# A change to a kernel

A Trainium2 kernel in raw Bass. Each change is traced through the code before it is run; then its result is given, and at the end why.

## The inputs

From the reference program:

~~~python
D_MODEL = 1024
BATCH = 1
SEQ = 256
DEPTH = 1
DEC_BATCH = 8
DEC_SEQ = 16
PAST_LEN = 512
CHUNK = 64
DK_A = 128
DV_A = 128
H_A = (D_MODEL // 2) // DV_A
QK_A = H_A * DK_A
V_A = H_A * DV_A
QKV_A = 2 * QK_A + V_A
CONV_W = 4
N_B = 64
H_B = (D_MODEL // 2) // N_B
D_B = H_B * N_B
W_LORA = 64
A_LORA = 64
G_LORA = 128
SHIFT_W = 3 * D_B + W_LORA + A_LORA + G_LORA
OFF_ALPHA = QKV_A
OFF_BETA = OFF_ALPHA + H_A
OFF_Z = OFF_BETA + H_A
OFF_RWKV = OFF_Z + V_A
OFF_MERGE = OFF_RWKV + SHIFT_W
IN_W = OFF_MERGE + 2 * D_MODEL
N_EXPERTS = 64
TOP_K = 8
N_GROUPS = 8
TOPK_GROUPS = 4
D_EXPERT = 256
D_SHARED = 256
ROUTED_SCALE = 2.5
DN_ALPHA = (2 * DEPTH) ** 0.25
DN_BETA = (8 * DEPTH) ** -0.25
LN_EPS = 1e-5
GN_EPS = 64e-5
RMS_EPS = 1e-6
kernel_name = 'hybrid_gdn_rwkv7_moe_stream_step'
~~~

The reference program's inputs, by name, type and shape:

~~~text
x_prompt: float32 [1, 256, 1024]
x_sample: float32 [8, 16, 1024]
c_prompt: float32 [1, 1024]
c_sample: float32 [8, 1024]
state_gdn_conv: float32 [1, 8, 3, 1536]
state_gdn: float32 [1, 8, 4, 128, 128]
state_rwkv_shift: float32 [1, 8, 1, 1792]
state_rwkv: float32 [1, 8, 8, 64, 64]
w_ada: float32 [1, 1024, 6144]
b_ada: float32 [1, 6144]
w_in: float32 [1, 1024, 5896]
conv_w: float32 [1, 4, 1536]
a_log: float32 [1, 4]
dt_bias: float32 [1, 4]
gdn_norm_w: float32 [1, 128]
mu_shift: float32 [1, 1792]
w0: float32 [1, 512]
w2: float32 [1, 64, 512]
a0: float32 [1, 512]
a2: float32 [1, 64, 512]
g2: float32 [1, 128, 512]
k_k: float32 [1, 512]
k_a: float32 [1, 512]
r_k: float32 [1, 8, 64]
lnx_g: float32 [1, 512]
lnx_b: float32 [1, 512]
p_a: float32 [1, 512, 1024]
p_b: float32 [1, 512, 1024]
w_o: float32 [1, 1024, 1024]
ln1_g: float32 [1, 1024]
ln1_b: float32 [1, 1024]
router_w: float32 [1, 1024, 64]
router_bias: float32 [1, 64]
we_gate: float32 [1, 64, 1024, 256]
we_up: float32 [1, 64, 1024, 256]
we_down: float32 [1, 64, 256, 1024]
ws_gate: float32 [1, 1024, 256]
ws_up: float32 [1, 1024, 256]
ws_down: float32 [1, 256, 1024]
ln2_g: float32 [1, 1024]
ln2_b: float32 [1, 1024]
~~~

## The kernel

This version passes the check below. Parts that the changes do not touch are left out, as marked.

~~~python
import concourse.bass as bass
from concourse import mybir
from contextlib import ExitStack
F32 = mybir.dt.float32
I32 = mybir.dt.int32
ALU = mybir.AluOpType
ACT = mybir.ActivationFunctionType
AX = mybir.AxisListType
P = 128
D = 1024
KC = D // P
SEQ = 256
NSEQ, LS = 8, 16
TILES = 3
T = TILES * P
HA = 4
HB, NB = 8, 64
# ... lines 18 to 20 left out
QB = QKV // P
SHIFT_W = 3 * DB + 64 + 64 + 128
RB = SHIFT_W // P
OFF_ALPHA = QKV
OFF_Z = QKV + 2 * HA
OFF_RWKV = OFF_Z + HA * P
OFF_MERGE = OFF_RWKV + SHIFT_W
# ... lines 28 to 33 left out
QW = 3 + SEQ + NSEQ * (LS + 3)
RW = 1 + SEQ + NSEQ * (LS + 1)
# ... lines 36 to 38 left out
RING = 3
# ... lines 40 to 44 left out
def hybrid_kernel(nc, x_prompt, x_sample, c_prompt, c_sample, state_gdn_conv, state_gdn,
# ... lines 46 to 51 left out
    with ctx:
# ... lines 53 to 55 left out
        def S(name):
            if name not in sems:
                sems[name] = ctx.enter_context(nc.semaphore(name))
            return sems[name]
# ... lines 60 to 68 left out
        def flat(t, n, off=0):
            names = "abcd"[:len(t.shape) - 1]
            ap = t[tuple([slice(None)] * len(t.shape))]
            if len(names) > 1:
                ap = ap.rearrange(f"p {' '.join(names)} -> p ({' '.join(names)})")
            return ap[:, off:off + n]
        ident = sb("ident", [P, P])
# ... lines 76 to 83 left out
        req_rows = sb("req_rows", [9, 2, P])
# ... lines 85 to 90 left out
        hT = sb("hT", [P, KC, T])
        cT = sb("cT", [P, KC, 9])
        modT = sb("modT", [P, 48, 9])
        qkv = sb("qkv", [P, QB, QW])
        rwp = sb("rwp", [P, RB, RW])
        zs = sb("zs", [P, TILES, DB])
        gate = sb("gate", [P, TILES, DB])
        ring = sb("ring", [P, RING, KC, 512])
# ... lines 99 to 111 left out
        NT = sb("NT", [P, 512])
        aT = sb("aT", [P, 512])
        MT = sb("MT", [P, HB, 512])
        inv = sb("inv", [P, 4, 3, 512])
        X, XT, T1, NL = inv[:, 0], inv[:, 1], inv[:, 2], inv[:, 3]
        xs = sb("xs", [P, TILES, D])
        states = sb("states", [P, 1024])
        Sg = states[:, 0:512]
# ... lines 120 to 128 left out
        h_rows = nc.dram_tensor("h_rows", [T, D], F32).ap()
        y_rows = nc.dram_tensor("y_rows", [T * N_ACT, D], F32).ap()
        c_sb = flat(gate, D)[0:9, :]
        mod_part = flat(MT, RING * 512, 1024)[0:105, :].rearrange("p (u n) -> p u n", u=RING)
# ... lines 133 to 148 left out
        DT = flat(xs, 512)
        Vt, R, vn, Kd, Ot = [flat(xs, 512, 512 * i) for i in range(1, 6)]
        gb = Ot
        vt, F3t, F4t, Zp, W1n, sp = [flat(xs, 512, 512 * i) for i in range(6)]
        Ss = flat(ring, 4096).rearrange("p (s h v) -> p s h v", s=NSEQ, h=HA)
        Zs = flat(ring, 4096, 4096).rearrange("p (s b v) -> p s b v", s=NSEQ, b=PAIRS)
        Zraw = flat(ring, 4096, 8192).rearrange("p (s b v) -> p s b v", s=NSEQ, b=PAIRS)
        sm = flat(ring, 4096, 8192).rearrange("p (a w s c) -> p a w s c", a=2, w=2, s=NSEQ)
        zout = flat(MT, 512)
        head_rows = NT[0:8, :]
        len_rows = flat(MT, T, 1792 + T)[0:8, :]
# ... lines 160 to 171 stand in the diff
        wd_ring = flat(inv, 6144).rearrange("p (a k n) -> p a k n", a=3, k=2)
        h2_tok = flat(MT, 3 * D).rearrange("p (t n) -> p t n", t=3)
        xt = flat(MT, 2 * D).rearrange("p (a n) -> p a n", a=2)
        hgT = flat(MT, 2 * D, 2 * D).rearrange("p (a k c) -> p a k c", a=2, k=KC)
        obuf = [flat(zs, D), flat(gate, D)]
        sil = flat(zs, 2 * DE, D).rearrange("p (a n) -> p a n", a=2)
        act_t = flat(gate, 2 * DE, D).rearrange("p (a n) -> p a n", a=2)
        actT = flat(rwp, 2 * DE, 4672).rearrange("p (a n) -> p a n", a=2)
        onehot = flat(qkv, 2 * TILES * P, 4096).rearrange("p (a t c) -> p a t c", a=2, t=TILES)
# ... lines 181 to 186 left out
        chosen = flat(aT, TILES * NE).rearrange("p (t e) -> p t e", t=TILES)
        y_sh = flat(F13, 3 * D).rearrange("p (t n) -> p t n", t=TILES)
        y_in = flat(ring, 3 * 4096).rearrange("p (a j n) -> p a j n", a=3, j=4)
# ... lines 190 to 195 stand in the diff
            return (6 if h % 2 == 0 else 2) + j
        def seqs(ap, n=LS):
            return ap.rearrange("p (s t) -> p s t", s=NSEQ)
        def tok(t):
            return slice(t * P, (t + 1) * P)
        def col(c):
            return par[:, c:c + 1]
        w_in_v = w_in[0].rearrange("(k p) n -> p k n", p=P)
        w_ada_v = w_ada[0].rearrange("(k p) n -> p k n", p=P)
# ... lines 205 to 213 stand in the diff
            for u in range(ROUND):
                task(0, u)
            with eng.Fori(1, full) as i:
# ... lines 217 to 226 left out
        def done(pre, name, k=0):
            shared = {"gu": 32, "wd": 16}.get(name, 0) if k == 0 else 0
# ... lines 229 to 238 left out
        def _(pool):
# ... lines 240 to 248 left out
            fill(ident[:, :], 0.0)
            where(ident[:, :], [[-1, P]], 0, 1, ALU.not_equal, 1.0)
            fill(flat(MT, RING * 512, 1024), 0.0)
# ... lines 252 to 299 left out
            pool.wait_ge(S("proj_mm"), NP_MG)
            pool.wait_ge(S("ab_mm"), 1)
            st.do(pool.memset(flat(ring, 4096, 8192), 0.0), "zraw_clear")
            for q in range(3):
                for l in range(LEVELS[q]):
                    for g in range(3):
# ... lines 306 to 308 left out
                        if l == 0 and g > 0:
                            pool.wait_ge(S("rw_mat"), HB * q + 4 * g)
# ... lines 311 to 314 left out
                        src = NT[:, :] if g == 0 else MT[:, 4 * (g - 1):4 * g, 0:P]
                        if g == 0:
                            src = src.rearrange("p (h i) -> p h i", h=4)
# ... lines 318 to 361 left out
        def _(sp_):
            def load(dst, src, name):
                sp_.dma_start(dst, src).then_inc(S(name), 16)
# ... lines 365 to 372 left out
            for b in range(QB):
                load(past_q[24 * (b % 4):24 * (b % 4 + 1), b // 4, :],
                     state_gdn_conv[0, :, :, tok(b)].rearrange("s w c -> (s w) c"), "past_in")
            with sp_.Fori(1, N_ADA // RING) as i:
                for u in range(RING):
                    sp_.wait_ge(S("ada_mm"), (i - 1) * RING + u + 1)
                    sp_.dma_start(ring[:, u], w_ada_v[:, :, bass.ds(i * (512 * RING) + 512 * u, 512)]
                                  ).then_inc(S(f"ring{u}"), 16)
            for j, (c0, w) in enumerate(RING_IN):
                n = N_ADA + j
                if j < RING:
                    sp_.wait_ge(S("ada_mm"), n - RING + 1)
                else:
                    sp_.wait_ge(S("proj_mm"), [4, 8, 12, 14, 17][j - RING])
                load(ring[:, n % RING, :, 0:w], w_in_v[:, :, c0:c0 + w], f"ring{n % RING}")
            sp_.wait_ge(S("proj_mm"), NP_MG)
            load(Ss, state_gdn[0].rearrange("s h k v -> k s h v"), "gdn_in")
            sp_.wait_ge(S("zraw_clear"), 1)
            for h in range(2):
                for s in range(NSEQ):
                    load(Zraw[64 * h:64 * h + 64, s, :, 64 * h:64 * h + 64],
                         state_rwkv[0, s, h:HB:2].rearrange("b v k -> v b k"), "rwkv_in")
# ... lines 395 to 406 left out
            n_out = 16 * (24 + 28)
            sp_.wait_ge(S("out"), n_out)
            sp_.wait_ge(S("seq_ev"), HA)
            sp_.dma_start(gdn_s[0].rearrange("s h k v -> k s h v"), Ss).then_inc(S("out"), 16)
            sp_.wait_ge(S("z_ev"), 16)
            for h in range(2):
                for s in range(NSEQ):
                    sp_.dma_start(rwkv_s[0, s, h:HB:2].rearrange("b v k -> v b k"),
# ... lines 415 to 455 stand in the diff
            def routed(pre, n_task):
                def task(i, u):
                    n = i * ROUND + u if isinstance(i, int) else None
# ... lines 459 to 464 stand in the diff
                        sp_.wait_ge(S("r_gu_mm"), NE)
                    sp_.dma_start(ring[:, slot, :, 0:DE], dyn(we_gate, e)).then_inc(S(f"r_gu{slot}"), 16)
                    sp_.dma_start(ring[:, slot, :, DE:2 * DE], dyn(we_up, e)).then_inc(S(f"r_gu{slot}"), 16)
                    if n is None or n >= 3:
                        sp_.wait_ge(S("r_dn_mm"), i * ROUND + u - 2 + done(pre, "dn_mm"))
                    elif pre == "a" and n == 2:
                        sp_.wait_ge(S("sdn_mm"), 3)
                    elif pre == "b":
# ... lines 473 to 483 left out
            for j in range(2 * TILES):
                if j >= 3:
                    sp_.wait_ge(S("y_used"), j - 2)
                load(y_in[:, j % 3], y_v[j // 2][:, 4 * (j % 2):4 * (j % 2) + 4, :], f"ring{j % 3}")
            for t in range(TILES):
                sp_.wait_ge(S("y_ready"), t + 1)
                dst = y_p[0, tok(t), :] if t < 2 else y_s.rearrange("s t d -> (s t) d")
                sp_.dma_start(dst, xs[:, t, :]).then_inc(S("out"), 16)
            sp_.wait_ge(S("out"), n_out + 48)
        @block.scalar
        def _(act):
            st = Steps(act, "act_chain")
            def load(dst, src, name):
                act.dma_start(dst, src).then_inc(S(name), 16)
            def f(out, in_, func, name=None, hold=True, **kw):
                st.do(act.activation(out, in_, func, **kw), name, hold)
# ... lines 500 to 507 left out
            load(par_a[C_ADA:C_ADA + 48, :], b_ada[0].rearrange("(b c) -> b c", c=P), "par_in")
            load(par_a[C_CONV:C_CONV + 48, :], conv_w[0].rearrange("w (b c) -> (w b) c", c=P), "par_in")
            load(par_a[C_MU:C_MU + RB, :], mu_shift[0].rearrange("(b c) -> b c", c=P), "par_in")
            for i, v in enumerate((w0[0], a0[0], k_k[0], k_a[0], r_k[0].rearrange("h n -> (h n)"))):
                load(par_b[4 * i:4 * i + 4, :], v.rearrange("(b c) -> b c", c=P), "par_in")
            load(a_neg[:, :], a_log[0].partition_broadcast(P), "row_in")
            load(dtb[:, :], dt_bias[0].partition_broadcast(P), "row_in")
            load(gnw[:, :], gdn_norm_w[0].partition_broadcast(P), "row_in")
            load(lnx[:, 0, :], lnx_g[0].partition_broadcast(P), "row_in")
            load(lnx[:, 1, :], lnx_b[0].partition_broadcast(P), "row_in")
            act.wait_ge(S("pool_chain"), n_ident[0])
            for n in range(N_ADA):
                act.wait_ge(S("ada_mm"), n + 1)
                if n >= RING:
                    act.wait_ge(S("ada_t"), n - RING + 1)
                for j in range(4):
                    rows = slice(32 * j, 32 * j + 9)
                    f(mod_part[rows, n % RING, :], bank[[3, 4, 6][n % RING]][rows, :], ACT.Copy,
                      "ada_row" if j == 3 else "act_chain", hold=False)
            load(w2a2[0:64, :], w2[0], "row_in")
            load(w2a2[64:128, :], a2[0], "row_in")
            load(g2_sb, g2[0], "row_in")
            load(w_ab[:, :, :], w_in_v[:, :, OFF_ALPHA:OFF_Z], "row_in")
            def projected(n):
                act.wait_ge(S("proj_mm"), n + 1)
                b = bank[4 + n % 4]
                row, pad = (rwp[:, n, :], 1) if n < RB else (qkv[:, n - NP_QKV, :], 3)
                f(row[:, pad:pad + SEQ], b[:, 0:SEQ], ACT.Copy, hold=False)
                f(row[:, pad + SEQ:].rearrange("p (s t) -> p s t", s=NSEQ)[:, :, pad:], seqs(b[:, SEQ:T]),
                  ACT.Copy, "proj_ev", hold=False)
# ... lines 538 to 543 stand in the diff
            act.wait_ge(S("mixed"), RB)
            f(rwp[0:64, 12, 0:T], rwp[0:64, 12, 0:T], ACT.Tanh)
            f(rwp[:, 13, 0:T], rwp[:, 13, 0:T], ACT.Sigmoid, "lora_in")
            for b in range(PAIRS):
                for w, (dst, c) in enumerate(((F1, C_W0), (F3, C_A0))):
                    act.wait_ge(S("lora_mm"), 2 * b + w + 1)
                    f(dst[:, b, :], bank[2 * (b % 2) + w][:, 0:T], ACT.Sigmoid, "lora_ev", hold=False,
                      bias=col(c + b))
            lengths(1)
            for t in range(3):
                act.wait_ge(S("proj_mm"), NP_Z + t + 1)
                f(zs[:, t, :], bank[4 + (NP_Z + t) % 4][:, :], ACT.Silu, "proj_ev", hold=False)
# ... lines 556 to 561 left out
            for t in range(3):
                act.wait_ge(S("gate_mm"), t + 1)
                f(gate[:, t, :], bank[1 + t][:, :], ACT.Copy, "gate_ev", hold=False)
            act.wait_ge(S("ab_ev"), 2)
            f(beta[:, :, :], ab[:, :, HA:2 * HA], ACT.Sigmoid, "beta")
# ... lines 567 to 580 left out
            for w in range(4):
                act.wait_ge(S("last_t"), w + 1)
                f(last_out[0:[108, 108, 108, 126][w], tok(w)], bank[w][0:[108, 108, 108, 126][w], 0:P],
                  ACT.Copy, "last_ev", hold=False)
            for i in range(8):
                act.wait_ge(S("z_turned"), i + 1)
                f(flat(ring, 512, 4096 + 512 * i), bank[4 + i % 4][:, :], ACT.Copy, "z_ev", hold=False)
            for q, t in enumerate(ORDER):
                act.wait_ge(S("gc"), q + 1)
# ... lines 590 to 595 stand in the diff
                        act.wait_ge(S("inv_t1"), n + 1)
                        if (q, l, g) == (0, 1, 2):
                            act.wait_ge(S("out"), 16 * 52)
# ... lines 599 to 605 stand in the diff
                act.wait_ge(S("w1_mm"), q + 1)
# ... lines 607 to 612 stand in the diff
                        act.wait_ge(S("z_turned"), 8 + i + 1)
# ... lines 614 to 630 stand in the diff
            f(rt[:, 0:3, :], bank[6][:, 0:3 * NE].rearrange("p (t e) -> p t e", t=3), ACT.Sigmoid, "scores", hold=False)
            for i in range(6):
                act.wait_ge(S("x_turned"), 12 + i + 1)
                f(h2_tok[:, i // 2, 512 * (i % 2):512 * (i % 2) + 512], bank[i][:, :], ACT.Copy, "h2_tok", hold=False)
            act.wait_ge(S("h2_tok"), 6)
            for t in range(3):
                load(h_rows[tok(t), :], h2_tok[:, t, :], "h_out")
            for j in range(3):
                act.wait_ge(S("sgu_mm"), j + 1)
                f(sil[:, j % 2, :], bank[6 + j % 2][:, 0:DE], ACT.Silu, "s_silu", hold=False)
                if j:
                    act.wait_ge(S("s_turn"), j)
                    f(actT[:, (j - 1) % 2, :], bank[6 + (j - 1) % 2][:, 0:2 * P], ACT.Copy, "s_actT", hold=False)
                    if j == 2:
                        act.wait_ge(S("sdn_mm"), 1)
                        for i in range(2):
                            f(y_sh[:, 0, 512 * i:512 * i + 512], bank[2 + i][:, :], ACT.Copy, "y_sh", hold=False)
            act.wait_ge(S("s_turn"), 3)
            f(actT[:, 0, :], bank[6][:, 0:2 * P], ACT.Copy, "s_actT", hold=False)
            for t in range(1, 3):
                act.wait_ge(S("sdn_mm"), t + 1)
                for i in range(2):
                    f(y_sh[:, t, 512 * i:512 * i + 512], bank[2 * (1 + t % 2) + i][:, :], ACT.Copy, "y_sh", hold=False)
            def routed(pre, n_task):
                def turned(i, u):
                    act.wait_ge(S("r_turn"), i * ROUND + u + 1 + done(pre, "turn"))
                    act.activation(hgT[:, u % 2, 0:4, :].rearrange("p k c -> p (k c)"), bank[0][:, :], ACT.Copy
                                   ).then_inc(S("r_hgA"), 1)
                def out_half(i, u):
# ... lines 660 to 662 left out
                    act.activation(obuf[u % 2][:, 0:512], bank[4][:, :], ACT.Copy).then_inc(S("r_oA"), 1)
# ... lines 664 to 687 left out
        def _(dve):
            st = Steps(dve, "dve_chain")
            V = nc.vector
            def tt(out, a, b, op, name=None, hold=True):
                st.do(V.tensor_tensor(out, a, b, op), name, hold)
# ... lines 693 to 699 left out
            def cp(out, a, name=None, hold=True):
                st.do(V.tensor_copy(out, a), name, hold)
# ... lines 702 to 721 left out
            dve.wait_ge(S("ada_t"), N_ADA)
# ... lines 723 to 725 left out
            def modulate(before, shift, scale, banks):
                for i in range(6):
                    t, k0 = i // 2, 4 * (i % 2)
                    dve.wait_ge(S("x_turned"), before + i + 1)
                    src = bank[banks[i]][:, :].rearrange("p (k t) -> p k t", k=4)
# ... lines 731 to 741 left out
            for b in range(RB):
                dve.wait_ge(S("proj_ev"), b + 1)
# ... lines 744 to 794 left out
            for b in range(QB):
# ... lines 796 to 800 left out
                dve.wait_ge(S("proj_ev"), NP_QKV + b + 1)
# ... lines 802 to 828 left out
            for q, t in enumerate(ORDER):
                kind = int(t == 2)
# ... lines 831 to 849 left out
                for h in range(HB):
                    dve.wait_ge(S("rw_mm"), HB * q + h + 1)
# ... lines 852 to 874 left out
                if t == 2:
                    for h in range(HA):
                        if h >= 2:
                            dve.wait_ge(S("seq_mm"), h - 1)
                        for w in range(2):
                            src = qkv[:, 4 * (1 - w) + h, tok(2)]
# ... lines 881 to 939 left out
                else:
                    tt(Y, Y, bank[0][:, :], ALU.add)
                    def pair_by_seq(b):
                        if b >= 2:
                            dve.wait_ge(S("seq_upd"), HA + b - 1)
                        for w, src in enumerate((sp, vt)):
                            tt(sm[:, b % 2, w], src[:, tok(b)].unsqueeze(1).broadcast_to([P, NSEQ, P]),
# ... lines 947 to 971 left out
                tt(Y2h, vt.rearrange(eight, h=8), over(bonus[:, t, :], NB), ALU.mult)
                tt(Y, Y, Y2, ALU.add)
                dve.wait_ge(S("gate_ev"), 3)
# ... lines 975 to 994 stand in the diff
                st.do(V.bn_aggr(stat[:, 1, 0:2], stat[:, 0, 0:12]))
                inv_root(stat[:, 1, 1:2], 1.0, LN_EPS, 7 + 3 * which + t)
                ts(xs[:, t, :], xs[:, t, :], stat[:, 1, 0:1], stat[:, 1, 1:2], ALU.subtract, ALU.mult)
                tt(xs[:, t, :], xs[:, t, :], ln_rows[:, 2 * which, :], ALU.mult)
                tt(xs[:, t, :], xs[:, t, :], ln_rows[:, 2 * which + 1, :], ALU.add, name)
            dve.wait_ge(S("gat_ev"), 8)
            dve.wait_ge(S("ln_in"), 16 * 6)
            dve.wait_ge(S("x_in"), 64)
            for t in range(TILES):
                dve.wait_ge(S("wo_mm"), 2 * t + 2)
                if t == 0:
                    dve.wait_ge(S("wo_mm"), 6)
                layernorm(t, [bank[[4, 5, 6, 7, 0, 1][2 * t + j]][:, :] for j in range(2)], 0, "x1")
            modulate(6, 24, 32, [2, 3, 4, 5, 6, 7])
            dve.wait_ge(S("scores"), 1)
            cp(count_up, bank[7][:, P:2 * P])
# ... lines 1011 to 1014 left out
            for t in range(TILES):
                sc, choice, tmp, m = rt[:, t, :], rt[:, 3, :], rt[:, 4, :], chosen[:, t, :]
                tt(choice, sc, r_bias, ALU.add)
# ... lines 1018 to 1046 left out
            def routed(pre, n_task):
                def spread(i, u):
                    e = expert_of(pre, i, u)
                    for t in range(TILES):
                        last = V.tensor_scalar(onehot[:, u % 2, t, :], count_up, float(first_slot(pre, u)),
                                               pos[:, t, bass.ds(e, 1)], ALU.add, ALU.is_equal)
                    last.then_inc(S("r_hot"), 1)
# ... lines 1054 to 1067 left out
                def task(i, u):
# ... lines 1069 to 1071 left out
                    if n is None or n + 3 < n_task:
                        spread(i, u + 3)
# ... lines 1074 to 1083 left out
                for u in range(3):
                    spread(0, u)
# ... lines 1086 to 1089 left out
            routed("a", NE)
            with dve.If(dve.value_load(most[0:1, 0:1], min_val=0, max_val=T) > P):
                for i in range(2):
                    dve.wait_ge(S(f"r_sc{i}"), 16 * NE // 2)
# ... lines 1094 to 1100 stand in the diff
                if j % 2:
                    t = j // 2
                    layernorm(t, [y_sh[:, t, 0:512], y_sh[:, t, 512:1024]], 1, "y_ready")
        @block.tensor
        def _(pe):
            st = Steps(pe, "pe_chain")
            mm, tr = nc.tensor.matmul, nc.tensor.transpose
            def sig(ins, name):
                st.do(ins, name, hold=False)
            pe.wait_ge(S("pool_chain"), n_ident[0])
            pe.wait_ge(S("c_silu"), 1)
            for k in range(KC):
                last = tr(bank[1][:, 9 * k:9 * k + 9], c_sb[:, tok(k)], ident[0:9, 0:9])
            sig(last, "start_t")
            def turn_x(banks, name):
                for i in range(6):
                    t, k0 = i // 2, 4 * (i % 2)
                    for k in range(4):
                        last = tr(bank[banks[i]][:, tok(k)], xs[:, t, (k0 + k) * P:(k0 + k + 1) * P], ident[:, :])
                    sig(last, name)
            pe.wait_ge(S("start_ev"), 1)
            with pe.Fori(0, N_ADA // RING) as i:
                for u in range(RING):
                    pe.wait_ge(S(f"ring{u}"), i * 16 + 16)
                    for k in range(KC):
                        last = mm(bank[[3, 4, 6][u]][32 * (k % 4):32 * (k % 4) + 9, :], cT[:, k, :],
                                  ring[:, u, k, :], start=(k < 4), stop=(k >= 4))
                    last.then_inc(S("ada_mm"), 1)
                for u in range(RING):
                    pe.wait_ge(S("ada_row"), i * RING + u + 1)
# ... lines 1131 to 1136 left out
            tr(bank[0][:, 0:110], par_a, ident[0:110, 0:110])
            sig(tr(bank[0][:, 110:130], par_b, ident[0:20, 0:20]), "start_t")
            pe.wait_ge(S("past_in"), 16 * (RB + QB))
            tr(bank[2][:, 0:112], past_r, ident[0:112, 0:112])
# ... lines 1141 to 1143 left out
            pe.wait_ge(S("x_in"), 32)
# ... lines 1145 to 1148 left out
            def ring_wait(n):
                u = n % RING
                ring_n[u] += 1
                pe.wait_ge(S(f"ring{u}"), 16 * ring_n[u])
                return u
            pe.wait_ge(S("hT"), 6)
            def project(n, u, c):
                if n >= 4:
                    pe.wait_ge(S("proj_ev"), n - 3)
                for k in range(KC):
                    last = mm(bank[4 + n % 4][:, 0:T], ring[:, u, k, tok(c)], hT[:, k, :],
                              start=(k == 0), stop=(k == KC - 1))
                sig(last, "proj_mm")
            def project_ring(j, blocks):
                u = (N_ADA + j) % RING
                if blocks[0] == 0:
                    ring_wait(N_ADA + j)
# ... lines 1166 to 1177 left out
            for b in range(PAIRS):
                for w in range(2):
# ... lines 1180 to 1183 left out
                    half = slice(64 * w, 64 * w + 64)
# ... lines 1185 to 1192 left out
            u = ring_wait(N_ADA + 4)
            for t in range(3):
                n = NP_Z + t
                pe.wait_ge(S("proj_ev"), n - 3)
# ... lines 1197 to 1206 left out
            for t in range(3):
                sig(mm(bank[1 + t][:, :], rwp[:, 13, tok(t)], g2_sb, start=True, stop=True), "gate_mm")
# ... lines 1209 to 1225 left out
            for b in range(8):
                if b >= 4:
                    pe.wait_ge(S("len_used"), PAIRS + b - 3)
                sig(mm(bank[b % 4][:, 0:T], ident[0:8, b:b + 1].broadcast_to([8, P]), len_rows,
# ... lines 1230 to 1232 left out
            for w in range(4):
                if w < 3:
                    src = last_q[:, 4 * w:4 * w + 4, :, :].rearrange("p b s w -> p (b s w)")
                else:
                    src = last_r[:, :, :].rearrange("p b s -> p (b s)")
                sig(tr(bank[w][0:src.shape[1], 0:P], src, ident[:, :]), "last_t")
            pe.wait_ge(S("rwkv_in"), 16 * 16)
            pe.wait_ge(S("proj_ev"), NP_MG)
            for i in range(8):
                if i >= 4:
                    pe.wait_ge(S("z_ev"), i - 3)
                for b in range(PAIRS):
                    last = tr(bank[4 + i % 4][:, tok(b)], Zraw[:, i, b, :], ident[:, :])
                sig(last, "z_turned")
            pe.wait_ge(S("z_ev"), 8)
# ... lines 1248 to 1257 stand in the diff
                pe.wait_ge(S("gb"), q + 1)
                for h in range(4):
                    mm(bank[6][:, tok(h)], gb[:, tok(h)], masks[:, kind, 1, :], start=True, stop=True)
                mm(bank[7][:, 0:4], masks[:, kind, 1, :], g_log[:, t, :], start=True, stop=True)
                mm(bank[7][:, 4:8], (same_seq if kind else ones)[:, :], g_log[:, t, :], start=True, stop=True)
                for h in range(4):
# ... lines 1264 to 1275 stand in the diff
                        pe.wait_ge(S("rw_mat"), HB * q + 2 * b - 2)
                    for i in range(4):
                        for j in range(2):
                            half = slice(64 * j, 64 * j + 64)
                            l_ = (F3[half, b, tok(t)], rwp[half, 4 + b, tok(t)])[i // 2]
                            r_ = (F1[half, b, tok(t)], rwp[half, b, tok(t)])[i % 2]
# ... lines 1282 to 1287 stand in the diff
                        pe.wait_ge(S("inv_nl"), n + 1)
                        if l:
                            pe.wait_ge(S("inv_x"), n - 2)
                        for h in range(4):
# ... lines 1292 to 1294 left out
                            else:
                                last = tr(bank[g][:, tok(h)], NL[:, g][:, tok(h)], ident[:, :])
# ... lines 1297 to 1309 left out
                if t < 2:
                    for h in range(4):
                        mm(bank[0][:, tok(h)], k_[h], Sg[:, tok(h)], start=True, stop=True)
                    for h in range(4):
                        mm(bank[1][:, tok(h)], q_[h], Sg[:, tok(h)], start=True, stop=True)
# ... lines 1315 to 1321 left out
                        sig(last, "seq_mm")
                for h in range(4):
                    tr(bank[2][:, tok(h)], v_[h], ident[:, :])
# ... lines 1325 to 1330 stand in the diff
                sig(last, "yr_mm")
                pe.wait_ge(S("vn"), q + 1)
                if t < 2:
# ... lines 1334 to 1338 left out
                if t == 2:
                    for h in range(4):
                        pe.wait_ge(S("seq_rhs"), h + 1)
                        if h >= 2:
                            pe.wait_ge(S("seq_ev"), h - 1)
                        for j in range(2):
                            last = mm(bank[upd_bank(h, j)][:, :], Kd[:, tok(h)],
# ... lines 1346 to 1352 stand in the diff
                    sig(last, "rt_t")
                pe.wait_ge(S("rtok"), 3 * q + 3)
                def head_cols(h):
                    return slice(NB * h, NB * h + NB)
                xt_h = [XT[:, 1 + h // 4][:, tok(h % 4)] for h in range(HB)]
# ... lines 1358 to 1376 left out
                for h in range(HB):
# ... lines 1378 to 1384 left out
                for b in range(PAIRS):
                    if t < 2:
                        mm(bank[4][:, tok(b)], rwp[:, b, tok(t)], Zp[:, tok(b)], start=True, stop=False)
                    for h in (2 * b, 2 * b + 1):
                        hc = head_cols(h)
                        mm(bank[4][:, hc], MT[:, h, P:2 * P], sp[:, hc], start=(t == 2), stop=False)
# ... lines 1391 to 1396 stand in the diff
                        if b >= 2:
                            pe.wait_ge(S("seq_ev"), HA + b - 1)
                        for j in range(2):
                            for w, tk in enumerate((F3t, F4t)):
# ... lines 1401 to 1405 left out
                    pe.wait_ge(S("branch_done"), 1)
                    for i in range(8):
                        if i >= 4:
                            pe.wait_ge(S("z_ev"), 8 + i - 3)
                        for b in range(PAIRS):
                            last = tr(bank[i % 4][:, tok(b)], Zs[:, i, b, :], ident[:, :])
# ... lines 1412 to 1417 stand in the diff
            for i in range(6):
                if i >= 3:
# ... lines 1420 to 1466 stand in the diff
            for t in range(3):
                for k in range(KC):
                    last = mm(bank[6][:, NE * t:NE * t + NE], hT[:, k, tok(t)], rw_sb[:, k, :],
                              start=(k == 0), stop=(k == KC - 1))
# ... lines 1471 to 1473 left out
            for i in range(6):
                for k in range(4):
                    last = tr(bank[i][:, tok(k)], hT[:, 4 * (i % 2) + k, tok(i // 2)], ident[:, :])
                sig(last, "x_turned")
            def s_gate_up(j):
                for k in range(KC):
                    last = mm(bank[6 + j % 2][:, :], hT[:, k, tok(j)], ring[:, 0, k, :],
                              start=(k == 0), stop=(k == KC - 1))
                sig(last, "sgu_mm")
            def s_turn(j):
                pe.wait_ge(S("s_act"), j + 1)
                for k in range(2):
                    last = tr(bank[6 + j % 2][:, tok(k)], act_t[:, j % 2, tok(k)], ident[:, :])
# ... lines 1487 to 1603 left out
~~~

## The check

Each version is built for the chip and then run in the instruction-level simulator with its race detector on. The run must end, and the outputs must be finite and agree with the reference within bounds. A version can fail by a data race, a semaphore race, a deadlock, NaN or inf, wrong values, a read of memory that it has not written, or a refusal by the build. The simulator fills memory that was never written with NaN and refuses most reads of bytes that still belong to an earlier tile. The race detector takes semaphore waits and drains, with what follows from them, as order. Queue order serves between TensorE's matmuls and transposes, except in the row-tile case below; on another engine it does not order a compute instruction's write after an earlier compute instruction's read, whatever the distance. It also counts as data races, when nothing orders them, two engines on one PSUM bank and 32-partition quadrant, reads included; two matmuls from different row tiles of one tiling mode into one bank and quadrant; and two Pool instructions in which different Q7 cores both read or both write the same 16 partitions, the cores being counted from each operand's start partition. A wait on an engine's compute instruction covers its earlier compute instructions. Most reads of SBUF or PSUM bytes last written under another tensor's name are refused, padding included.

## Change 1, to the kernel above

~~~diff
--- before.py
+++ after.py
@@ -160,12 +160,15 @@
         last_out = flat(inv, 512, 4096)
         yT = flat(inv, 2 * PAIRS * T).rearrange("p (w b t) -> p w b t", w=2, b=4)
         ga_rows = flat(inv, 2048, 3072)[0:9, :]
-        sgA = flat(qkv, 8 * T).rearrange("p (b t) -> p b t", b=8)
-        sgB = flat(rwp, 8 * T).rearrange("p (b t) -> p b t", b=8)
+        sg = flat(ring, 16 * T).rearrange("p (b t) -> p b t", b=16)
+        mg_w = [flat(ring, 2048, 16 * T + 2048 * i).rearrange("p (k n) -> p k n", k=KC) for i in range(3)]
+        pab = [flat(t, 4096).rearrange("p (k n) -> p k n", k=4) for t in (rwp, qkv)]
+        w_o_sb = [flat(ring, 4096, 8192).rearrange("p (k n) -> p k n", k=KC),
+                  flat(rwp, 4096).rearrange("p (k n) -> p k n", k=KC)]
         merged = flat(MT, 8 * T).rearrange("p (b t) -> p b t", b=8)
         mtmp = flat(MT, 2 * T, 8 * T).rearrange("p (a t) -> p a t", a=2)
-        ga_tok = flat(qkv, 4096).rearrange("p (k n) -> p k n", k=2)
-        ln_rows = flat(rwp, 4096).rearrange("p (a n) -> p a n", a=4)
+        ga_tok = [t.rearrange("p (k n) -> p k n", k=2) for t in (flat(ring, 2 * D, 16 * T), flat(rwp, 2 * D))]
+        ln_rows = flat(qkv, 4096).rearrange("p (a n) -> p a n", a=4)
         rw_sb = flat(rwp, 512, 4096).rearrange("p (a n) -> p a n", a=KC)
         r_bias = flat(rwp, NE, 4608)
         lt = flat(MT, 1024)
@@ -190,6 +193,16 @@
         bank = [ctx.enter_context(nc.psum_tensor(f"bank{i}", [P, 512], F32)) for i in range(8)]
         def rw_bank(h):
             return bank[[6, 7, 4, 5][h % 4]]
+        MG_STEPS = {(1, "kv"): [7], (1, "av"): [2, 3], (1, "ry"): [6, 7, 2],
+                    (2, "g"): [0], (2, "kq"): [1], (2, "kv"): [7], (2, "av"): [2, 3], (2, "ry"): [6, 7, 2]}
+        MG_END, mg_n = [0, 1], 0
+        for key, banks in MG_STEPS.items():
+            MG_STEPS[key] = [(mg_n + i, bk) for i, bk in enumerate(banks)]
+            mg_n += len(banks)
+        MG_END = [(mg_n + i, bk) for i, bk in enumerate(MG_END)]
+        GA_STEPS = [(which, kind, j) for which in range(2) for kind in range(2) for j in range(2)]
+        def ga_bank(i):
+            return [0, 1, 2, 3, 2, 3, 2, 3][i]
         def level_half(ap, l, odd):
             return ap.rearrange("p (b two x) -> p b two x", two=2, x=1 << l)[:, :, odd, :]
         def upd_bank(h, j):
@@ -205,9 +218,10 @@
         w_o_v = w_o[0].rearrange("(k p) n -> p k n", p=P)
         RING_IN = [(OFF_RWKV, 512), (OFF_RWKV + 512, 512), (OFF_RWKV + 1024, 512), (OFF_RWKV + 1536, 256),
                    (OFF_Z, 512), (0, 512), (512, 512), (1024, 512)]
-        MERGE_IN = [(OFF_MERGE + 512 * i, 512) for i in range(4)]
         N_ADA = 12
-        N_RING = N_ADA + len(RING_IN) + len(MERGE_IN) + 4
+        RING_BASE = [len(range(i, N_ADA + len(RING_IN), RING)) for i in range(RING)]
+        RING_MG = [RING_BASE[i] + len(range(i, 8, 3)) for i in range(RING)]
+        RING_END = [RING_MG[0] + 2, RING_MG[1] + 1, RING_MG[2] + 1]
         NP_Z, NP_QKV, NP_MG, NP_END = RB, RB + 3, RB + QB + 3, RB + QB + 3 + 16
         def rounds(eng, task, n_task):
             full = (n_task - 3) // ROUND
@@ -415,41 +429,37 @@
                                   Zraw[64 * h:64 * h + 64, s, :, 64 * h:64 * h + 64]).then_inc(S("out"), 16)
             n_out += 16 * 17
             sp_.wait_ge(S("out"), n_out)
-            merge_src = [(w_in_v[:, :, c0:c0 + w], None) for c0, w in MERGE_IN]
-            merge_src += [(w[0].rearrange("(k p) n -> p k n", p=P), 4) for w in (p_a, p_b)]
-            merge_src += [(w_o_v[:, :, 512 * i:512 * i + 512], None) for i in range(2)]
-            free = [None, None, None, ("proj_mm", NP_MG + 4), ("proj_mm", NP_MG + 8), ("proj_mm", NP_MG + 12),
-                    ("proj_mm", NP_MG + 16), ("pab_mm", 15)]
-            for j, (src, k) in enumerate(merge_src):
-                n = N_ADA + len(RING_IN) + j
-                if j == RING:
-                    sp_.wait_ge(S("branch_done"), 3)
-                    sp_.dma_start(gdn_p[0, 0].rearrange("h k v -> k h v"),
-                                  Sg[:, :].rearrange("p (h v) -> p h v", h=4)).then_inc(S("out"), 16)
-                    load(xs[:, 0:2, :], x_prompt[0].rearrange("(t p) d -> p t d", p=P), "x_in")
-                    load(xs[:, 2, :], x_sample.rearrange("s t d -> (s t) d"), "x_in")
-                    sp_.wait_ge(S("z_ev"), 17)
-                    for h in range(2):
-                        sp_.dma_start(rwkv_p[0, 0, h:HB:2].rearrange("b v k -> v b k"),
-                                      zout.rearrange("p (b k) -> p b k", b=4)[64 * h:64 * h + 64, :, 64 * h:64 * h + 64]
-                                      ).then_inc(S("out"), 16)
-                    n_out += 48
-                if free[j]:
-                    sp_.wait_ge(S(free[j][0]), free[j][1])
-                dst = ring[:, n % RING]
-                if k:
-                    dst = flat(ring, 4096, 4096 * (n % RING)).rearrange("p (k n) -> p k n", k=k)
-                load(dst, src, f"ring{n % RING}")
-            sp_.wait_ge(S("merged"), 8)
+            for i in range(8):
+                if i >= 3:
+                    sp_.wait_ge(S("proj_mm"), NP_MG + 2 * (i - 3) + 2)
+                load(mg_w[i % 3], w_in_v[:, :, OFF_MERGE + 256 * i:OFF_MERGE + 256 * (i + 1)], f"ring{i % 3}")
+            sp_.wait_ge(S("branch_done"), 3)
+            load(pab[0], p_a[0].rearrange("(k p) n -> p k n", p=P), "ring0")
+            load(pab[1], p_b[0].rearrange("(k p) n -> p k n", p=P), "ring1")
+            sp_.dma_start(gdn_p[0, 0].rearrange("h k v -> k h v"),
+                          Sg[:, :].rearrange("p (h v) -> p h v", h=4)).then_inc(S("out"), 16)
+            sp_.wait_ge(S("z_ev"), 17)
+            for h in range(2):
+                sp_.dma_start(rwkv_p[0, 0, h:HB:2].rearrange("b v k -> v b k"),
+                              zout.rearrange("p (b k) -> p b k", b=4)[64 * h:64 * h + 64, :, 64 * h:64 * h + 64]
+                              ).then_inc(S("out"), 16)
+            n_out += 48
+            sp_.wait_ge(S("proj_mm"), NP_END)
+            load(w_o_sb[0], w_o_v[:, :, 0:512], "ring2")
+            load(xs[:, 0:2, :], x_prompt[0].rearrange("(t p) d -> p t d", p=P), "x_in")
+            load(xs[:, 2, :], x_sample.rearrange("s t d -> (s t) d"), "x_in")
+            load(r_bias, router_bias[0].partition_broadcast(P), "ln_in")
+            load(rw_sb, router_w[0].rearrange("(k p) n -> p k n", p=P), "ln_in")
+            sp_.wait_ge(S("pa_mm"), 8)
+            load(w_o_sb[1], w_o_v[:, :, 512:1024], "ring0")
+            sp_.wait_ge(S("pb_mm"), 8)
             for i, v in enumerate((ln1_g, ln1_b, ln2_g, ln2_b)):
                 load(ln_rows[:, i, :], v[0].partition_broadcast(P), "ln_in")
-            load(r_bias, router_bias[0].partition_broadcast(P), "ln_in")
-            load(rw_sb, router_w[0].rearrange("(k p) n -> p k n", p=P), "ln_in")
             def col_w(w):
                 return w.rearrange("(k p) n -> p k n", p=P)
             def dyn(w, e):
                 return w[0, bass.ds(e, 1)].rearrange("e (k p) n -> p (e k) n", p=P)
-            sp_.wait_ge(S("wo_mm"), 6)
+            sp_.wait_ge(S("merged"), 8)
             load(ring[:, 0, :, 0:DE], col_w(ws_gate[0]), "r_gu0")
             load(ring[:, 0, :, DE:2 * DE], col_w(ws_up[0]), "r_gu0")
             load(wd_ring[:, 0], col_w(ws_down[0]), "r_wd0")
@@ -459,6 +469,9 @@
                     slot, e = weight_slot(pre, u), expert_of(pre, i, u)
                     if n is None or n >= 3:
                         sp_.wait_ge(S("r_gu_mm"), i * ROUND + u - 2 + done(pre, "gu_mm"))
+                    elif pre == "a" and n == 0:
+                        sp_.wait_ge(S("x1"), 3)
+                        sp_.wait_ge(S("gat_mm"), 8)
                     elif pre == "a" and n == 2:
                         sp_.wait_ge(S("sgu_mm"), 3)
                     elif pre == "b":
@@ -538,6 +551,12 @@
             def conv_silu(j):
                 act.wait_ge(S("conv_sum"), j + 1)
                 f(qkv[:, j, 0:T], conv_acc[:, j % 2, :], ACT.Silu, "conv_silu", hold=False)
+            def merge_gates(steps):
+                for b, bk in steps:
+                    act.wait_ge(S("proj_mm"), NP_MG + b + 1)
+                    f(sg[:, b, :], bank[bk][:, 0:T], ACT.Sigmoid, "proj_ev", hold=False)
+            def mg(q, key):
+                merge_gates(MG_STEPS.get((q, key), []))
             act.wait_ge(S("past_ev"), 2)
             for n in range(RB):
                 projected(n)
@@ -590,6 +609,10 @@
                 f(eg[:, :], gc[:, :], ACT.Exp, "decay_exp", hold=False)
                 act.wait_ge(S("dt"), q + 1)
                 f(DT, DT, ACT.Exp, "decay_exp", hold=False)
+                if q == 1:
+                    act.wait_ge(S("out"), 16 * (52 + 17))
+                mg(q, "g")
+                mg(q, "kq")
                 for l in range(1, LEVELS[q]):
                     for g in range(3):
                         n = INV0[q] + 3 * l + g
@@ -599,7 +622,9 @@
                         f(T1[:, g], bank[g][:, :], ACT.Copy, "inv_t1e", hold=False)
                 act.wait_ge(S("kv_t"), q + 1)
                 f(Vt, bank[2][:, :], ACT.Copy, "vt_a", hold=False)
+                mg(q, "kv")
                 root(stat[:, 0, 0:4], 2 * q + 1)
+                mg(q, "av")
                 for i, dst in enumerate((vt, F3t, F4t)):
                     act.wait_ge(S("rt_t"), 3 * q + i + 1)
                     f(dst, bank[[7, 0, 1][i]][:, :], ACT.Copy, "rtok", hold=False)
@@ -607,6 +632,7 @@
                 f(W1n, bank[2][:, :], ACT.Copy, "w1n", hold=False, scale=-1.0)
                 act.wait_ge(S("sp_mm"), q + 1)
                 f(sp, bank[3][:, :], ACT.Copy, "sp", hold=False)
+                mg(q, "ry")
                 root(stat[:, 1, 0:8], 2 * q + 2)
                 if t == 2:
                     for i in range(8):
@@ -614,17 +640,14 @@
                         f(flat(ring, 512, 8192 + 512 * i), bank[i % 4][:, :], ACT.Copy, "z_ev", hold=False)
             act.wait_ge(S("z_turned"), 17)
             f(zout, bank[0][:, :], ACT.Copy, "z_ev", hold=False)
-            for n in range(NP_MG, NP_END):
-                act.wait_ge(S("proj_mm"), n + 1)
-                b = n - NP_MG
-                f((sgA if b < 8 else sgB)[:, b % 8, :], bank[4 + n % 4][:, 0:T], ACT.Sigmoid, "proj_ev", hold=False)
+            merge_gates(MG_END)
             for i in range(4):
                 act.wait_ge(S("ga_t"), i + 1)
-                f(ga_rows[:, 512 * i:512 * i + 512], bank[4 + i][0:9, :], ACT.Copy, "ga_r", hold=False)
+                f(ga_rows[:, 512 * i:512 * i + 512], bank[[4, 5, 6, 4][i]][0:9, :], ACT.Copy, "ga_r", hold=False)
             act.wait_ge(S("merged"), 8)
-            for i in range(8):
+            for i, (which, kind, j) in enumerate(GA_STEPS):
                 act.wait_ge(S("gat_mm"), i + 1)
-                f(ga_tok[:, i // 4, 512 * (i % 4):512 * (i % 4) + 512], bank[i % 4][:, :], ACT.Copy, "gat_ev", hold=False)
+                f(ga_tok[which][:, kind, 512 * j:512 * j + 512], bank[ga_bank(i)][:, :], ACT.Copy, "gat_ev", hold=False)
             for t in range(3):
                 root(stat[:, 1, 1:2], 7 + t)
             act.wait_ge(S("route_mm"), 1)
@@ -975,20 +998,20 @@
                 tt(gate[:, t, :], gate[:, t, :], Y, ALU.mult, "branch_done")
             for i in range(6):
                 dve.wait_ge(S("y_t"), i + 1)
-                cp(yT[:, i // 3, :, tok(i % 3)], bank[1 + i % 3][:, :].rearrange("p (b t) -> p b t", b=4), "yT")
+                cp(yT[:, i // 3, :, tok(i % 3)], bank[[7, 2, 3][i % 3]][:, :].rearrange("p (b t) -> p b t", b=4), "yT")
             dve.wait_ge(S("proj_ev"), NP_END)
             dve.wait_ge(S("out"), 16 * (52 + 17 + 3))
             for c in range(8):
-                dve.wait_ge(S("pab_mm"), 2 * c + 1)
-                tt(mtmp[:, 0], bank[c % 2][:, 0:T], sgA[:, c, :], ALU.mult)
-                dve.wait_ge(S("pab_mm"), 2 * c + 2)
-                tt(mtmp[:, 1], bank[2 + c % 2][:, 0:T], sgB[:, c, :], ALU.mult)
+                dve.wait_ge(S("pa_mm"), c + 1)
+                tt(mtmp[:, 0], bank[[0, 1, 4, 5][c % 4]][:, 0:T], sg[:, c, :], ALU.mult)
+                dve.wait_ge(S("pb_mm"), c + 1)
+                tt(mtmp[:, 1], bank[2 + c % 2][:, 0:T], sg[:, 8 + c, :], ALU.mult)
                 tt(merged[:, c, :], mtmp[:, 0], mtmp[:, 1], ALU.add, "merged")
             def layernorm(t, src_banks, which, name):
                 kind = int(t == 2)
                 for j in range(2):
                     half = slice(512 * j, 512 * j + 512)
-                    tt(lt[:, half], src_banks[j], ga_tok[:, kind, 1024 * which + 512 * j:1024 * which + 512 * j + 512],
+                    tt(lt[:, half], src_banks[j], ga_tok[which][:, kind, 512 * j:512 * j + 512],
                        ALU.mult)
                     stt(xs[:, t, half], xs[:, t, half], DN_ALPHA, lt[:, half], ALU.mult, ALU.add)
                     st.do(V.bn_stats(stat[:, 0, 6 * j:6 * j + 6], xs[:, t, half]))
@@ -1094,7 +1117,7 @@
                 routed("b", 2 * NE)
             dve.wait_ge(S("y_sh"), 6)
             for j in range(2 * TILES):
-                dve.wait_ge(S(f"ring{j % 3}"), 16 * (len(range(j % 3, N_RING, RING)) + j // 3 + 1))
+                dve.wait_ge(S(f"ring{j % 3}"), 16 * (RING_END[j % 3] + j // 3 + 1))
                 for i in range(4):
                     tt(y_sh[:, j // 2, :], y_sh[:, j // 2, :], y_in[:, j % 3, i, :], ALU.add,
                        "y_used" if i == 3 else None)
@@ -1248,10 +1271,27 @@
             pe.wait_ge(S("last_ev"), 4)
             pe.wait_ge(S("gdn_in"), 16)
             pe.wait_ge(S("F_ready"), 1)
+            mg_done = [0]
+            def merge_gates(steps):
+                for b, bk in steps:
+                    i = b // 2
+                    if b % 2 == 0:
+                        pe.wait_ge(S(f"ring{i % 3}"), 16 * (RING_BASE[i % 3] + i // 3 + 1))
+                    for k in range(KC):
+                        last = mm(bank[bk][:, 0:T], mg_w[i % 3][:, k, tok(b % 2)], hT[:, k, :],
+                                  start=(k == 0), stop=(k == KC - 1))
+                    sig(last, "proj_mm")
+                    mg_done[0] = NP_MG + b + 1
+            def mg(q, key):
+                merge_gates(MG_STEPS.get((q, key), []))
+            def mg_left():
+                if mg_done[0]:
+                    pe.wait_ge(S("proj_ev"), mg_done[0])
             for q, t in enumerate(ORDER):
                 kind = int(t == 2)
                 if q:
                     pe.wait_ge(S("branch_done"), q)
+                mg_left()
                 q_ = [qkv[:, h, tok(t)] for h in range(4)]
                 k_ = [qkv[:, 4 + h, tok(t)] for h in range(4)]
                 v_ = [qkv[:, 8 + h, tok(t)] for h in range(4)]
@@ -1264,12 +1304,14 @@
                     last = mm(bank[7][:, 8 + 8 * h:16 + 8 * h], gb[:, tok(h)],
                               seq_rows[:, :] if kind else ones[:, 0:8], start=True, stop=True)
                 sig(last, "g_mm")
+                mg(q, "g")
                 pe.wait_ge(S("dt"), q + 1)
                 for h in range(4):
                     mm(bank[6][:, tok(h)], k_[h], k_[h], start=True, stop=True)
                 for h in range(4):
                     last = mm(bank[7][:, tok(h)], k_[h], q_[h], start=True, stop=True)
                 sig(last, "kq_mm")
+                mg(q, "kq")
                 pe.wait_ge(S("gdn_mat"), q + 1)
                 for b in range(PAIRS):
                     if b >= 2:
@@ -1282,6 +1324,7 @@
                             last = mm(rw_bank(2 * b + j)[:, tok(i)], l_, r_, start=True, stop=True)
                             if i == 3:
                                 sig(last, "rw_mm")
+                mg_left()
                 for l in range(LEVELS[q]):
                     for g in range(3):
                         n = INV0[q] + 3 * l + g
@@ -1325,6 +1368,7 @@
                 for h in range(4):
                     last = tr(bank[3][:, tok(h)], k_[h], ident[:, :])
                 sig(last, "kv_t")
+                mg(q, "kv")
                 pe.wait_ge(S("R"), q + 1)
                 for h in range(4):
                     last = mm(bank[4][:, tok(h)], XT[:, 0][:, tok(h)], R[:, tok(h)], start=True, stop=True)
@@ -1346,7 +1390,9 @@
                                       sm[:, h % 2, 0, 4 * j:4 * j + 4, :].rearrange("p s v -> p (s v)"),
                                       start=True, stop=True)
                         sig(last, "seq_upd")
+                mg(q, "av")
                 pe.wait_ge(S("gdn_done"), q + 1)
+                mg_left()
                 for i, src in enumerate((rwp[:, 8:12, :], F3, rwp[:, 4:8, :])):
                     for b in range(PAIRS):
                         last = tr(bank[[7, 0, 1][i]][:, tok(b)], src[:, b, tok(t)], ident[:, :])
@@ -1391,6 +1437,7 @@
                         last = mm(bank[4][:, hc], MT[:, h, 3 * P:4 * P], vt[:, hc], start=False,
                                   stop=(t == 2 or h % 2 == 1))
                 sig(last, "ry_mm")
+                mg(q, "ry")
                 if t == 2:
                     for b in range(PAIRS):
                         pe.wait_ge(S("seq_rhs"), HA + b + 1)
@@ -1412,6 +1459,7 @@
                         sig(last, "z_turned")
                     pe.wait_ge(S("z_ev"), 16)
             pe.wait_ge(S("branch_done"), 3)
+            mg_left()
             for b in range(PAIRS):
                 last = tr(bank[0][:, tok(b)], Zb[:, tok(b)], ident[:, :])
             sig(last, "z_turned")
@@ -1420,47 +1468,56 @@
                     pe.wait_ge(S("yT"), i - 2)
                 src = (zs if i < 3 else gate)[:, i % 3, :]
                 for b in range(4):
-                    last = tr(bank[1 + i % 3][:, tok(b)], src[:, tok(b)], ident[:, :])
+                    last = tr(bank[[7, 2, 3][i % 3]][:, tok(b)], src[:, tok(b)], ident[:, :])
                 sig(last, "y_t")
-            n = NP_MG
-            for j in range(4):
-                u = ring_wait(N_ADA + len(RING_IN) + j)
-                for c in range(4):
-                    project(n, u, c)
-                    n += 1
+            pe.wait_ge(S("z_ev"), 17)
+            merge_gates(MG_END)
+            for i in range(4):
+                for b in range(4):
+                    last = tr(bank[[4, 5, 6, 4][i]][0:9, tok(b)], modT[:, [16, 20, 40, 44][i] + b, :], ident[:, :])
+                sig(last, "ga_t")
+                if i == 2:
+                    pe.wait_ge(S("ga_r"), 1)
             pe.wait_ge(S("yT"), 6)
-            pe.wait_ge(S("z_ev"), 17)
-            ua = ring_wait(N_ADA + len(RING_IN) + 4)
-            ub = ring_wait(N_ADA + len(RING_IN) + 5)
+            mg_left()
+            pe.wait_ge(S("ga_r"), 4)
+            pe.wait_ge(S("ring0"), 16 * (RING_MG[0] + 1))
+            def by_p(w, c, bk):
+                for k in range(4):
+                    last = mm(bank[bk][:, 0:T], pab[w][:, k, tok(c)], yT[:, w, k, :], start=(k == 0), stop=(k == 3))
+                sig(last, "pb_mm" if w else "pa_mm")
+            for c in range(4):
+                by_p(0, c, [0, 1, 4, 5][c])
+            pe.wait_ge(S("ring1"), 16 * (RING_MG[1] + 1))
             for c in range(8):
                 if c >= 2:
                     pe.wait_ge(S("merged"), c - 1)
-                for w, u in enumerate((ua, ub)):
-                    pv = flat(ring, 4096, 4096 * u).rearrange("p (k n) -> p k n", k=4)
-                    for k in range(4):
-                        last = mm(bank[2 * w + c % 2][:, 0:T], pv[:, k, tok(c)], yT[:, w, k, :],
-                                  start=(k == 0), stop=(k == 3))
-                    sig(last, "pab_mm")
-            pe.wait_ge(S("proj_ev"), NP_END)
+                by_p(1, c, 2 + c % 2)
+                if c < 4:
+                    pe.wait_ge(S("merged"), c + 1)
+                    by_p(0, c + 4, [0, 1, 4, 5][c])
+            pe.wait_ge(S("merged"), 8)
+            def spread(i):
+                which, kind, j = GA_STEPS[i]
+                if i >= 6:
+                    pe.wait_ge(S("gat_ev"), i - 1)
+                sig(mm(bank[ga_bank(i)][:, :], req_rows[:, kind, :], ga_rows[:, 512 * (2 * which + j):][:, 0:512],
+                       start=True, stop=True), "gat_mm")
             for i in range(4):
-                for b in range(4):
-                    last = tr(bank[4 + i][0:9, tok(b)], modT[:, [16, 20, 40, 44][i] + b, :], ident[:, :])
-                sig(last, "ga_t")
-            pe.wait_ge(S("ga_r"), 4)
-            pe.wait_ge(S("merged"), 8)
-            for i in range(8):
-                if i >= 4:
-                    pe.wait_ge(S("gat_ev"), i - 3)
-                sig(mm(bank[i % 4][:, :], req_rows[:, i // 4, :], ga_rows[:, 512 * (i % 4):512 * (i % 4) + 512],
-                       start=True, stop=True), "gat_mm")
-            pe.wait_ge(S("gat_ev"), 8)
-            uo = [ring_wait(N_ADA + len(RING_IN) + 6 + i) for i in range(2)]
+                spread(i)
+            pe.wait_ge(S("ring2"), 16 * (RING_MG[2] + 1))
+            pe.wait_ge(S("ring0"), 16 * (RING_MG[0] + 2))
             for t in range(3):
+                if t == 2:
+                    pe.wait_ge(S("gat_ev"), 4)
                 for i in range(2):
                     for k in range(KC):
-                        last = mm(bank[[4, 5, 6, 7, 0, 1][2 * t + i]][:, :], merged[:, k, tok(t)], ring[:, uo[i], k, :],
+                        last = mm(bank[[4, 5, 6, 7, 0, 1][2 * t + i]][:, :], merged[:, k, tok(t)], w_o_sb[i][:, k, :],
                                   start=(k == 0), stop=(k == KC - 1))
                     sig(last, "wo_mm")
+            for i in range(4, 8):
+                spread(i)
+            pe.wait_ge(S("gat_ev"), 8)
             pe.wait_ge(S("x1"), 3)
             turn_x([2, 3, 4, 5, 6, 7], "x_turned")
             pe.wait_ge(S("hT"), 12)
~~~

### Trace

1. The hunks, in order.
- Views: `sg` is ring floats 0..6143. `mg_w[0..2]` are ring 6144..8191, 8192..10239 and 10240..12287. `pab` is rwp and qkv 0..4095. `w_o_sb` is ring 8192..12287 and rwp 0..4095. `ga_tok` is ring 6144..8191 and rwp 0..2047. `ln_rows` moves to qkv.
- Tables `MG_STEPS`, `MG_END`, `GA_STEPS` and `ga_bank`.
- Ring counts `RING_BASE`, `RING_MG` and `RING_END`.
- The SP merge loads: eight 256-column pieces on `ring{i % 3}`, then pab, w_o, x, router and ln rows. Later waits change from `wo_mm` to `merged`, and expert n == 0 gains waits.
- ACT: gate evacuation inside the branch loop, `ga_r` banks, `gat_ev` targets.
- DVE: yT banks 7, 2, 3; `pa_mm`/`pb_mm`; the split `ga_tok`; the `RING_END` wait.
- PE: interleaved gate matmuls with `mg_left`, the ga_t turns, by_p, spread, and w_o from `w_o_sb`.

2. Gate numbering. (1,kv) gives b0, (1,av) b1-2, (1,ry) b3-5. Then (2,g) b6, (2,kq) b7, (2,kv) b8, (2,av) b9-10, (2,ry) b11-13. `MG_END` gives b14-15 in banks 0 and 1. That is 16, as `NP_END` says. PE and ACT walk the same table, so `proj_mm` and `proj_ev` keep one order.

3. Is the ring free when q = 1 writes it? `Ss` (0..4095) and `Zraw` (8192..) leave by DMA. ACT holds at `act.wait_ge(S("out"), 16 * (52 + 17))` before its first `sg` write, and SP waits for the same count before the first `mg_w` load. `Zs` (4096..8191) was read by PE transposes that precede `z_ev` 16, for which SP waits. This closes.

4. Counts. 20 earlier slots give `RING_BASE` = [7, 7, 6]. The eight pieces add 3, 3, 2, so `RING_MG` = [10, 10, 8]. pab0 and w_o[1] add two to ring0, pab1 one to ring1, w_o[0] one to ring2, so `RING_END` = [12, 11, 9]. The final totals agree.

5. Slot reuse. Piece i = 3 waits for `proj_mm` NP_MG+2, which is b0 and b1 of piece 0. Piece 7 waits for NP_MG+10, which is b8 and b9 of piece 4, the previous holder of `mg_w[1]`. No piece is overwritten early, and PE had waited for the earlier DMA on that semaphore before each new one.

6. Do the pab loads keep that discipline on ring0? pab0 is issued after `sp_.wait_ge(S("branch_done"), 3)`. Piece 6 (b12, b13) is on ring0, and PE waits for 16*(7+2+1) = 160 before b12, inside `mg(2, "ry")`. ACT runs `mg(q, "ry")` before `root(stat[:, 1, 0:8], 2 * q + 2)`, which supplies the norm root in the q = 2 branch. If DVE's `branch_done` takes that root, as its place suggests (the consuming lines are left out), piece 6 is consumed before pab0 is issued. ring0 is not the weak one.

7. The same test on ring1. Piece 7 is on ring{7 % 3} = ring1 and carries b14 and b15. Before it ring1 stands at 16*9 = 144. SP runs `load(mg_w[1], ..., "ring1")` for i = 7, waits for `branch_done` 3, loads pab0, then `load(pab[1], ..., "ring1")`. PE waits for piece 7 only in `merge_gates(MG_END)`: `pe.wait_ge(S(f"ring{i % 3}"), 16 * (...))` with i = 7, value 16*(7+2+1) = 160. That wait stands after PE's own `branch_done` 3, after the `y_t` turns and after `z_ev` 17.

8. What could order piece 7's arrival before pab1's issue? `branch_done` 3 needs gates only up to b13, since `MG_STEPS` ends at b13. No engine waits for ring1 above 144 before then. SP waits for no ring semaphore itself. The first ring1 wait above 144 is PE's 160, and it does not precede pab1's issue. So both DMAs may be in flight, each adding 16 in parts: 144 can rise to 176, and 160 can be reached from a mixture of both. The Trainium skill (DMA: Bandwidth & Descriptors) says exactly this of two DMAs in flight on one semaphore, and that completion is not FIFO per issuing engine. The wait at 160 does not prove that `mg_w[1]` has landed, so b14's matmul is not ordered behind its weights. The later `RING_MG[1] + 1` = 11, 176, is the full sum and is sound.

9. ring2 and ring0 afterwards. w_o[0] on ring2 waits for `proj_mm` NP_END, when piece 5 has long been consumed. w_o[1] on ring0 waits for `pa_mm` 8, after PE's wait for 176. Both close.

10. PSUM. (1,kv) uses bank 7 after the rw matrices have been read, as the pool's `rw_mat` waits precede the inversion. `mg_left` comes before the bank 0-2 inversion, the rt turns and the next q. At the end `z_ev` 17 frees bank 0 and `mg_left` covers banks 2 and 7. The fourth ga turn into bank 4 waits for `ga_r` 1. by_p waits for `ga_r` 4 and the proj evacuations. Whether bank 3 at (q,av) and bank 6 at (q,ry) have been fully read depends on DVE lines left out; no verdict rests on them.

11. Output tail. `ga_tok[1]` overlays `w_o_sb[1]` at rwp 0..2047. Spreads 4..7 are issued after all w_o matmuls, so ACT's write follows those reads. Spread 6 waits for `gat_ev` 5, which frees bank 2; w_o t == 2 waits for `gat_ev` 4, which frees banks 0 and 1. `ring[:, 0]` and `wd_ring[:, 0]` load after `merged` 8, when `sg` and yT have been read. Expert 0 adds `x1` 3 and `gat_mm` 8, covering `ga_tok[0]` and `ga_rows`. No cycle appears: DVE's `gat_ev` 8 needs only PE work queued before the `x1` wait.

12. Weighing. Layouts, totals and bank hand-overs hold where printed. One fault stands on the printed lines: ring1's wait at 160 can be met by increments of piece 7 and of pab1 together. It is structural, whatever the usual timing, and a detector that follows only waits should report it. The unordered read of `mg_w[1]` is its consequence, so a data-race report is the nearest alternative. The forecast is a semaphore race on ring1.

Verdict before the run: it fails with a semaphore race (chance of passing: 14 in 100).

### Result

The version failed with a semaphore race.

~~~text
SemaphoreRace: PE (I-7021) waits for semaphore $123 ring1 >= 160, which can be met by SP (I-1034) (incremented it to 160) and also by SP (I-1037) (incremented it to 176): on hardware the wait may pass after either.
~~~

## Trying a fix

Steps 7 and 8 found it: PE's `ring1 >= 160` is piece 7's wait; SP I-1034 matches that piece (to 160), I-1037 `pab[1]` (to 176). `pab[1]` needs a consumed count: ring2, last awaited at b10. `w_o_sb[0]`, issued after `NP_END`, can take ring1, keeping the early load.

~~~diff
--- before.py
+++ after.py
@@ -436,5 +436,5 @@
             sp_.wait_ge(S("branch_done"), 3)
             load(pab[0], p_a[0].rearrange("(k p) n -> p k n", p=P), "ring0")
-            load(pab[1], p_b[0].rearrange("(k p) n -> p k n", p=P), "ring1")
+            load(pab[1], p_b[0].rearrange("(k p) n -> p k n", p=P), "ring2")
             sp_.dma_start(gdn_p[0, 0].rearrange("h k v -> k h v"),
                           Sg[:, :].rearrange("p (h v) -> p h v", h=4)).then_inc(S("out"), 16)
@@ -446,5 +446,5 @@
             n_out += 48
             sp_.wait_ge(S("proj_mm"), NP_END)
-            load(w_o_sb[0], w_o_v[:, :, 0:512], "ring2")
+            load(w_o_sb[0], w_o_v[:, :, 0:512], "ring1")
             load(xs[:, 0:2, :], x_prompt[0].rearrange("(t p) d -> p t d", p=P), "x_in")
             load(xs[:, 2, :], x_sample.rearrange("s t d -> (s t) d"), "x_in")
@@ -1489,5 +1489,5 @@
             for c in range(4):
                 by_p(0, c, [0, 1, 4, 5][c])
-            pe.wait_ge(S("ring1"), 16 * (RING_MG[1] + 1))
+            pe.wait_ge(S("ring2"), 16 * (RING_MG[2] + 1))
             for c in range(8):
                 if c >= 2:
@@ -1506,5 +1506,5 @@
             for i in range(4):
                 spread(i)
-            pe.wait_ge(S("ring2"), 16 * (RING_MG[2] + 1))
+            pe.wait_ge(S("ring1"), 16 * (RING_MG[1] + 1))
             pe.wait_ge(S("ring0"), 16 * (RING_MG[0] + 2))
             for t in range(3):
~~~

PE's wait for ring2 128 precedes b10 and `ry_mm`, so `pab[1]` should follow it through `branch_done` 3 and raise ring2 to 144. `w_o_sb[0]` follows b14 through `NP_END` and raises ring1 to 176. `RING_END` stays [12, 11, 9], and no wait is added, so no new cycle arises. The remaining risk is a hidden fault: the ring0 order and the bank 3 and bank 6 hand-overs rest partly on left-out lines. Chance of passing: 77 in 100.

The patched version passed the check.

The pass confirms that the `ring1` fault is gone. The patch cures it by exchanging two semaphores: the loads stay where they were, no wait is added, and the `RING_END` totals hold. It gives up nothing of the change, and the printed code shows no further place to mend. The order of `pab[1]` behind PE's `ring2` wait runs through left-out DVE lines, as does the `ring0` order that the forecast names; the patched version was not run on a chip.

## Why change 1 failed

The deciding rule is the message's, and the Trainium skill (DMA: Bandwidth & Descriptors) states it too: DMAs in flight on one semaphore can together fill a count, and only the full increment means landed data. Before the change, each merge load that reused a slot with its semaphore waited for the matmuls that had consumed the previous load, and PE had waited for that load's count before those matmuls.

A chip could be harmed: 160 can be made of partial increments of both DMAs, and PE may then read `mg_w[1]` before it is filled (not run). Issue order on SP does not prevent this.

The trace in hindsight. Steps 7 and 8 decided it, and they hold. Steps 4 and 5 hold on recounting: `RING_BASE` 7, 7, 6; `RING_MG` 10, 10, 8; `RING_END` 12, 11, 9; b8 and b9 for piece 7's reuse. Step 6 cleared `ring0` on the condition that left-out DVE lines consume the norm root; the message names only `ring1`, and the patched version passes with `ring0` unchanged, which fits. Step 10 left bank 3 at `(q, "av")` and bank 6 at `(q, "ry")` open; the patched version keeps those placements and passes the race detector.

To carry over. When a change adds, moves or interleaves the DMAs or the waits of a semaphore, check for each count that a wait names, the last piece's included, that every DMA beyond that count is issued after that wait, or after another wait which shows that the counted increments have arrived. DMAs of which only the total is awaited need no wait between them.
